# A change to a kernel

A Trainium2 kernel in raw Bass for eight cores. Each change is traced through the code before it is run; then its result is given, and at the end why.

## The inputs

From the reference program:

~~~python
D_MODEL = 1024
BATCH = 1
SEQ = 1024
DEPTH = 1
CHUNK = 64
WINDOW = 128
WIN_CHUNKS = WINDOW // CHUNK
HEAD_DIM = 64
N_Q_HEADS = 8
N_KV_HEADS = 2
Q_PER_KV = N_Q_HEADS // N_KV_HEADS
ATTN_WIDTH = N_Q_HEADS * HEAD_DIM
KV_WIDTH = N_KV_HEADS * HEAD_DIM
ROPE_THETA = 10000.0
CONV_WIDTH = D_MODEL // 2
CONV_K = 3
D_FF = 2816
FFN_RES = 0.5
ALPHA = (2.0 * DEPTH) ** 0.25
BETA = (8.0 * DEPTH) ** -0.25
LN_EPS = 1e-5
N_COND = 9
MAX_OFFSET = 1 << 14
SPLIT_Q = ATTN_WIDTH
SPLIT_K = SPLIT_Q + KV_WIDTH
SPLIT_V = SPLIT_K + KV_WIDTH
SPLIT_CB = SPLIT_V + CONV_WIDTH
SPLIT_CC = SPLIT_CB + CONV_WIDTH
SPLIT_CX = SPLIT_CC + CONV_WIDTH
SPLIT_GA = SPLIT_CX + D_MODEL
IN_WIDTH = SPLIT_GA + D_MODEL
kernel_name = "hybrid_swa_shortconv_macaron_encoder"
~~~

The reference program's inputs, by name, type and shape, before any split over the cores:

~~~text
x: float32 [1, 1024, 1024]
c: float32 [1, 1024]
positions: int32 [1, 1024]
w_cond: float32 [1, 1024, 9216]
b_cond: float32 [1, 9216]
ffn1_w1: float32 [1, 1024, 2816]
ffn1_w3: float32 [1, 1024, 2816]
ffn1_w2: float32 [1, 2816, 1024]
ln1_g: float32 [1, 1024]
ln1_b: float32 [1, 1024]
w_in: float32 [1, 1024, 4352]
attn_sinks: float32 [1, 8]
conv_w: float32 [1, 3, 512]
w_branch_attn: float32 [1, 512, 1024]
w_branch_conv: float32 [1, 512, 1024]
w_out: float32 [1, 1024, 1024]
ln2_g: float32 [1, 1024]
ln2_b: float32 [1, 1024]
ffn2_w1: float32 [1, 1024, 2816]
ffn2_w3: float32 [1, 1024, 2816]
ffn2_w2: float32 [1, 2816, 1024]
ln3_g: float32 [1, 1024]
ln3_b: float32 [1, 1024]
~~~

## The kernel

This version passes the check below. Parts that the changes do not touch are left out, as marked.

~~~python
from contextlib import ExitStack
import concourse.bass as bass
from concourse import mybir
import numpy as np
F32 = mybir.dt.float32
F32R = mybir.dt.float32r
I32 = mybir.dt.int32
ALU = mybir.AluOpType
ACT = mybir.ActivationFunctionType
AX = mybir.AxisListType
P = 128
CORES = 8
D = 1024
SEQ = 1024
TOK = SEQ // CORES
CHUNK = 64
HALO = CHUNK
KEYS = HALO + TOK
BAND = 2 * CHUNK
KD = D // P
D_FF = 2816
HEAD_DIM = 64
Q_HEADS = 8
KV_HEADS = 2
GROUP = Q_HEADS // KV_HEADS
ATTN_WIDTH = Q_HEADS * HEAD_DIM
CONV_WIDTH = D // 2
CONV_TILES = CONV_WIDTH // P
CONV_K = 3
N_COND = 9
ALPHA = 2.0 ** 0.25
FFN_RES = 0.5
LN_EPS = 1e-5
SCALE = HEAD_DIM ** -0.5
MASKED = -3.0e38
ROPE_THETA = 10000.0
ROPE_HALF = HEAD_DIM // 2
UNIT = 2048
NB = 512
RAW_SLOTS = 9
WARM_UP = 4
SPLIT_SLOTS = 4
AHEAD = 2
FF_CHUNKS = [NB] * (D_FF // NB) + [D_FF % NB]
N_CHUNKS = len(FF_CHUNKS)
TOGETHER = [2, 1]
def ffn_units(first, together):
    gate, up, down, at = [], [], [], first
    def take(chunk):
        nonlocal at
        n = D * FF_CHUNKS[chunk] // (P * UNIT)
        at += n
        return list(range(at - n, at))
    for j in range(N_CHUNKS):
        gate.append(take(j))
        up.append(take(j))
        if j == together - 1:
            units = list(range(first, at))
            for i in range(together):
                gate[i], up[i] = units[2 * i::2 * together], units[2 * i + 1::2 * together]
        if j == together:
            down += [take(i) for i in range(together)]
        elif j > together:
            down.append(take(j - 1))
    down.append(take(N_CHUNKS - 1))
    return gate, up, down, at
GATE1, UP1, DOWN1, at_ = ffn_units(0, TOGETHER[0])
FFN1_UNITS = at_
MIX_PARTS = [("q", 2), ("gate_b", 2), ("kv", 1), ("gate_c", 2), ("conv_x", 2), ("ma0", 2),
             ("ma1", 2), ("mc0", 2), ("mc1", 2), ("a0", 1), ("c0", 1), ("a1", 1), ("c1", 1),
             ("out", 4)]
MIX = {}
for name_, n_ in MIX_PARTS:
    MIX[name_] = list(range(at_, at_ + n_))
    at_ += n_
MIX_END = at_
GATE2, UP2, DOWN2, N_WEIGHTS = ffn_units(MIX_END, TOGETHER[1])
FFN = [(GATE1, UP1, DOWN1), (GATE2, UP2, DOWN2)]
PLAIN_PARTS = ["q", "gate_b", "ma0", "ma1", "mc0"]
PLAIN = {w for p in PLAIN_PARTS for w in MIX[p]} | {GATE2[0][0], UP2[0][0]}
TAIL = [N_WEIGHTS - 2, N_WEIGHTS - 1]
TAIL_PIECES = [(0, 0, 256), (0, 256, 512), (1, 0, 512), (0, 512, 768), (0, 768, 1024),
               (1, 512, 768), (1, 768, 1024)]
PLAIN |= set(TAIL)
SPLIT = [w for w in range(N_WEIGHTS) if w not in PLAIN]
SPLIT_NO = {w: i for i, w in enumerate(SPLIT)}
N_COND_UNITS = N_COND * KD // 2
def cond_blocks(c):
    if c < KD:
        return [(1, c), (0, c)]
    v, m = divmod(c - KD, KD // 2)
    return [(2 + v, 2 * m), (2 + v, 2 * m + 1)]
N_START = 4 * TOGETHER[0]
START = [("cond", 0), ("cond", 1), ("weight", 0), ("weight", 1), ("cond", 2), ("cond", 3),
         ("weight", 2), ("weight", 3), ("cond", 4), ("cond", 5), ("weight", 4), ("weight", 5),
         ("cond", 6), ("weight", 6), ("weight", 7), ("cond", 7)]
def stream_order():
    order, c = list(START), KD
    after = {}
    with_ffn = 14
    for i in range(with_ffn):
        after[N_START + 2 + i * (FFN1_UNITS - N_START - 2) // with_ffn] = 1
    for part, n in (("gate_c", 0), ("gate_c", 1), ("conv_x", 0), ("conv_x", 1), ("ma0", 0),
                    ("ma0", 1), ("ma1", 0), ("mc0", 0), ("mc1", 0), ("q", 1)):
        after[MIX[part][n]] = 1
    after[UP2[1][1]], after[UP2[3][1]], after[DOWN2[4][0]] = 1, 1, 2
    for w in range(N_START, N_WEIGHTS):
        order.append(("weight", w))
        for _ in range(after.get(w, 0)):
# ... lines 110 to 113 left out
STREAM = stream_order()
PLACE = {u: s for s, u in enumerate(STREAM)}
N_ROWS = 6
T_BCOND = 0
T_LN = T_BCOND + N_COND * KD
T_CONV = T_LN + N_ROWS * KD
T_SINK = T_CONV + CONV_K * CONV_TILES
T_INV = T_SINK + Q_HEADS
T_EPS = T_INV + ROPE_HALF
T_HASHALO = T_EPS + 1
T_MASK = T_HASHALO + 1
T_EYE = T_MASK + 1
T_ALL = T_EYE + P
TWO_PI = 2.0 * np.pi
# ... lines 128 to 130 left out
ROUND = float(1.5 * 2.0 ** 23)
PI_BELOW = float(np.nextafter(np.float32(np.pi), np.float32(0)))
Y = 4
YH = 6
Y_PARTS = [[(0, 512, Y), (512, 1024, Y + 1)], [(0, 512, Y), (512, 768, Y + 1), (768, 1024, 7)]]
GATE_BANK = [[0, 4] + [0] * (N_CHUNKS - 2), [2] * N_CHUNKS]
UP_BANK = [[2, 6] + [2] * (N_CHUNKS - 2), [3] * N_CHUNKS]
TURN_BANK = [UP_BANK[0], [6] * N_CHUNKS]
SCORE_BANK = [4, 6]
WARM_BANK = 6
ROW_BANK = [0, 2, 0, 2, 2, 0]
C_BANK, X_BANK, XH_BANK = 6, 4, 6
FIRST_TILES = [[(k, 0, part) for k in range(4) for part in range(2)]
# ... lines 144 to 148 left out
GATE_ROW_CHUNK = [4, N_CHUNKS - 1]
GROW_BANK = [0, 5, 0]
RESIDUAL_CHUNKS = [2, 3]
def encoder_block(nc, stream, c_row, x_t, x_main, x_halo, table, pos, out):
    with ExitStack() as ctx:
        def sem(name):
            return ctx.enter_context(nc.semaphore(name))
        at = [nc.sbuf_base + (-nc.sbuf_base) % 32]
        def place(name, shape, dt=F32, offset=None):
            size = 4 * int(np.prod(shape[1:]))
            size += (-size) % 32
            if offset is None:
                offset = at[0]
                at[0] += size
            t = nc.alloc_sbuf_tensor_at(name, shape, dt, offset=offset)
            return t, offset + size
        raw, _ = place("raw", [P, RAW_SLOTS, UNIT])
        w_hi, _ = place("w_hi", [P, SPLIT_SLOTS, UNIT], F32R)
        w_lo, _ = place("w_lo", [P, RAW_SLOTS, UNIT], F32R, nc.sbuf_base + (-nc.sbuf_base) % 32)
        h_a, _ = place("h_a", [P, KD, 2 * P], F32R)
        h_b, _ = place("h_b", [P, KD, P], F32R)
        h_full, _ = place("h_full", [P, KD, KEYS])
        silu_c, _ = place("silu_c", [P, D])
        xm, _ = place("xm", [P, D])
        pre, _ = place("pre", [P, D])
        ln_rows, _ = place("ln_rows", [P, N_ROWS, D])
        grow, _ = place("grow", [P, D])
        tab, _ = place("tab", [P, T_ALL])
        pos_i, _ = place("pos_i", [P, 2], I32)
        pos_f, _ = place("pos_f", [P, 2])
        mod, _ = place("mod", [P, N_COND, KD])
        base, _ = place("base", [P, 2, KD])
        coef0, _ = place("coef0", [P, 2, KD])
        coef, _ = place("coef", [P, 2, 2, KD])
        gcol, _ = place("gcol", [P, KD])
        gate_col, _ = place("gate_col", [P, 3, KD])
        stats, _ = place("stats", [P, 2, 6 * len(Y_PARTS[1])])
        mv, _ = place("mv", [P, 2, 2])
        std, _ = place("std", [P, 2, 1])
        rstd, _ = place("rstd", [P, 2, 1])
        ang, _ = place("ang", [P, 2, ROPE_HALF])
        turn, _ = place("turn", [P, 2, ROPE_HALF])
        turns, _ = place("turns", [P, 2, ROPE_HALF])
        cos_t, _ = place("cos_t", [P, 2, ROPE_HALF])
        sin_t, _ = place("sin_t", [P, 2, ROPE_HALF])
        nsin_t, _ = place("nsin_t", [P, 2, ROPE_HALF])
        soft, _ = place("soft", [P, 6, Q_HEADS])
        warm, _ = place("warm", [P, 1])
        ones, _ = place("ones", [P, P])
# ... lines 198 to 207 left out
        hi_start, _ = place("hi_start", [P, SPLIT_SLOTS, UNIT], F32R, ffn_end)
# ... lines 209 to 221 left out
        gc_at = o
        gate_c, o = place("gate_c", [P, CONV_WIDTH], F32, o)
        gc_s, o = place("gc_s", [HALO, CONV_WIDTH], F32, o)
        gch_at = o
# ... lines 226 to 229 left out
        gate_b, o = place("gate_b", [P, CONV_WIDTH], F32, o)
        u_t, o = place("u_t", [P, CONV_TILES, CONV_K - 1 + TOK], F32, o)
        c_t, o = place("c_t", [P, CONV_TILES, TOK], F32, o)
        cv_a, o = place("cv_a", [P, CONV_TILES, P], F32R, o)
        cv_b, o = place("cv_b", [P, CONV_TILES, P], F32R, o)
        at_a, o = place("at_a", [P, GROUP, P], F32R, o)
        at_b, o = place("at_b", [P, GROUP, P], F32R, o)
        sig_a, o = place("sig_a", [P, D], F32, o)
        late = o
        xh, o = place("xh", [HALO, D], F32, late)
        pre_h, o = place("pre_h", [HALO, D], F32, o)
        y_s, o = place("y_s", [HALO, D], F32, o)
        end = o
        prob, o = place("prob", [P, Q_HEADS, BAND], F32, late)
        prob_t, o = place("prob_t", [P, Q_HEADS, P], F32, o)
        mg_t, o = place("mg_t", [P, NB], F32, o)
        end = max(end, o)
        sig_c, _ = place("sig_c", [P, D], F32, t2_at)
        mg_a, _ = place("mg_a", [P, KD, P], F32R, gc_at)
        mg_b, _ = place("mg_b", [P, KD, P], F32R, gch_at)
        mg, _ = place("mg", [P, D], F32, late)
        g_t, o = place("g_t", [P, 2 * len(TAIL), P], F32, ffn_end)
        assert end <= nc.sbuf_usable_end, (end, nc.sbuf_usable_end)
        ps = ctx.enter_context(nc.psum_tensor("ps", [P, 8, NB], F32))
        def hi_tile(w):
            i = SPLIT_NO[w]
            if SPLIT_SLOTS <= i < N_START:
                return hi_start[:, i - SPLIT_SLOTS, :]
            return w_hi[:, i % SPLIT_SLOTS, :]
        eye = tab[:, T_EYE:T_EYE + P]
        eye_h = tab[0:HALO, T_EYE:T_EYE + HALO]
        has_halo = tab[:, T_HASHALO:T_HASHALO + 1]
        c_one = grow[0:1, :]
        xh_first = pre[0:HALO, :]
        raw_in = [sem(f"raw_in{i}") for i in range(RAW_SLOTS)]
        tab_in, c_in = sem("tab_in"), sem("c_in")
        xm_in, xh_in, pos_in = sem("xm_in"), sem("xh_in"), sem("pos_in")
        ones_made, c_spread, x_turned, xt_read, xh_kept = (
            sem("ones_made"), sem("c_spread"), sem("x_turned"), sem("xt_read"), sem("xh_kept"))
        tail_in = [sem(f"tail_in{i}") for i in range(len(TAIL_PIECES))]
        stored = sem("stored")
        hi_done, lo_done, cond_done, unit_mm = (sem("hi_done"), sem("lo_done"), sem("cond_done"),
                                                sem("unit_mm"))
        silu_c_done = sem("silu_c_done")
# ... lines 274 to 283 left out
        varh_done, stdh_done, xnh_done, xnh_turned = (sem("varh_done"), sem("stdh_done"),
                                                      sem("xnh_done"), sem("xnh_turned"))
        hh_made, hh_ready = sem("hh_made"), sem("hh_ready")
        angles_done, trig_done = sem("angles_done"), sem("trig_done")
        q_roped, k_roped, kh_roped, v_read, kv_moved, v_halo = (
            sem("q_roped"), sem("k_roped"), sem("kh_roped"), sem("v_read"), sem("kv_moved"),
            sem("v_halo"))
        qk_turned, qk_read, scores_mm, max_done, exp_done, sums_done, prob_done = (
            sem("qk_turned"), sem("qk_read"), sem("scores_mm"), sem("max_done"),
            sem("exp_done"), sem("sums_done"), sem("prob_done"))
        prob_turned, probt_read, av_mm, at_hi, at_ready = (
            sem("prob_turned"), sem("probt_read"), sem("av_mm"), sem("at_hi"), sem("at_ready"))
        gc_read, gc_moved, cx_moved, u_done, uh_done, gb_read = (
            sem("gc_read"), sem("gc_moved"), sem("cx_moved"), sem("u_done"), sem("uh_done"),
            sem("gb_read"))
        u_turned, ut_read, tap_done, conv_done, cv_hi, cv_ready = (
            sem("u_turned"), sem("ut_read"), sem("tap_done"), sem("conv_done"), sem("cv_hi"),
            sem("cv_ready"))
        sig_done, mg_done, mg_turned, mg_hi, mg_ready = (
            sem("sig_done"), sem("mg_done"), sem("mg_turned"), sem("mg_hi"), sem("mg_ready"))
        y_ready, out_part = sem("y_ready"), sem("out_part")
        dve_step = sem("dve_step")
        block = ctx.enter_context(nc.Block())
        @block.sync
        def _(sp):
            def slot_free(s):
                if s >= RAW_SLOTS:
                    kind, n = STREAM[s - RAW_SLOTS]
                    if kind == "weight":
                        sp.wait_ge(unit_mm, n + 1)
                    else:
                        sp.wait_ge(cond_done, 2 * n + 2)
            def load_unit(s):
                slot_free(s)
                sp.dma_start(raw[:, s % RAW_SLOTS, :], stream[s]).then_inc(raw_in[s % RAW_SLOTS], 16)
            sp.dma_start(c_one, c_row).then_inc(c_in, 16)
            sp.dma_start(tab[:, :], table).then_inc(tab_in, 16)
            for s in range(len(STREAM) - len(TAIL)):
                load_unit(s)
                if s == 0:
                    sp.dma_start(xm[:, :], x_main).then_inc(xm_in, 16)
                    sp.dma_start(xh_first, x_halo).then_inc(xh_in, 16)
            def tail_columns(t, lo, hi):
                return t.rearrange("p (t d) -> p t d", d=D)[:, :, lo:hi]
            for w in TAIL:
                slot_free(PLACE[("weight", w)])
            for piece, (i, lo, hi) in enumerate(TAIL_PIECES):
                s = PLACE[("weight", TAIL[i])]
                sp.dma_start(tail_columns(raw[:, s % RAW_SLOTS, :], lo, hi),
                             tail_columns(stream[s], lo, hi)).then_inc(tail_in[piece], 16)
            for n in range(2):
                cols = slice(n * NB, (n + 1) * NB)
                sp.wait_ge(y_ready, n + 1)
                sp.dma_start(out[:, cols], xm[:, cols]).then_inc(stored, 16)
            sp.wait_ge(stored, 32)
        @block.tensor
        def _(pe):
            def products(dst, a, b, hi, lo, first, last):
                pe.matmul(dst, a, hi, start=first, stop=False)
                pe.matmul(dst, b, hi, start=False, stop=False)
                return pe.matmul(dst, a, lo, start=False, stop=last)
            def halo_products(dst, a, hi, lo, first, last):
                pe.matmul(dst, a, hi, start=first, stop=False)
                return pe.matmul(dst, a, lo, start=False, stop=last)
            def split_parts(w, cols):
                return (hi_tile(w)[:, cols],
                        w_lo[:, PLACE[("weight", w)] % RAW_SLOTS, cols])
            def plain_tile(w, kk, bank, k):
                s = PLACE[("weight", w)]
                slot = s % RAW_SLOTS
                if kk == 0:
                    pe.wait_ge(raw_in[slot], 16 * (s // RAW_SLOTS + 1))
                mm = pe.matmul(ps[:, bank, :], h_full[:, k, 0:P],
                               raw[:, slot, kk * NB:(kk + 1) * NB], start=(k == 0),
                               stop=(k == KD - 1))
                if kk == UNIT // NB - 1:
                    mm.then_inc(unit_mm, 1)
            def unit_tile(units, i, kk, bank, width, a, b, halo):
                w, depth = units[i], UNIT // width
                k = i * depth + kk
                if kk == 0:
                    pe.wait_ge(lo_done, SPLIT_NO[w] + 1)
                first, last = k == 0, k == len(units) * depth - 1
                hi, lo = split_parts(w, slice(kk * width, (kk + 1) * width))
                mm = products(ps[:, bank, 0:width], a[:, k, 0:P], b[:, k, :], hi, lo, first, last)
                if halo is not None:
                    mm = halo_products(ps[:, halo, 0:width], a[:, k, P:2 * P], hi, lo, first, last)
                if kk == depth - 1:
                    mm.then_inc(unit_mm, 1)
            def project(units, bank, width, a=h_a, b=h_b, halo=None, between=None):
                for i in range(len(units)):
                    for kk in range(UNIT // width):
                        unit_tile(units, i, kk, bank, width, a, b, halo)
                    if i == 0 and between is not None:
                        between()
            def project_plain(units, bank, ready=None):
                depth = UNIT // NB
                for i, w in enumerate(units):
                    for kk in range(depth):
                        if ready is not None:
                            ready(i * depth + kk)
                        plain_tile(w, kk, bank, i * depth + kk)
            def project_own(units, bank):
                for i, w in enumerate(units):
                    for kk in range(UNIT // NB):
                        if w in PLAIN:
                            plain_tile(w, kk, bank, i * (UNIT // NB) + kk)
                        else:
                            unit_tile(units, i, kk, bank, NB, h_a, h_b, None)
            def turn_g(f, j):
                pe.wait_ge(g_done, f * N_CHUNKS + j + 1)
                if f == 0:
                    pe.wait_ge(gh_done, j + 1)
                for t in range(FF_CHUNKS[j] // P):
                    cols = slice(t * P, (t + 1) * P)
                    mm = pe.transpose(ps[:, TURN_BANK[f][j], cols], g[:, cols], eye)
                if f == 0:
                    for t in range(FF_CHUNKS[j] // P):
                        mm = pe.transpose(ps[:, TURN_BANK[f][j] + 1, t * HALO:(t + 1) * HALO],
                                          g_h[:, t * P:(t + 1) * P], eye_h)
                mm.then_inc(g_turned, 1)
            def down_unit(f, j, i, own=True, halo=True):
                w = FFN[f][2][j][i]
                pe.wait_ge(g_ready, f * N_CHUNKS + j + 1)
                pe.wait_ge(lo_done, SPLIT_NO[w] + 1)
                final = w == FFN[f][2][-1][-1]
                for n, (c0, c1, bank) in enumerate(Y_PARTS[f]):
# ... lines 411 to 424 left out
            def tail_piece(piece):
                i, lo, hi = TAIL_PIECES[piece]
                s = PLACE[("weight", TAIL[i])]
                c0, bank = next((c0, bank) for c0, c1, bank in Y_PARTS[1] if c0 <= lo < c1)
                pe.wait_ge(g_ready, 2 * N_CHUNKS - 1 + i)
                pe.wait_ge(tail_in[piece], 16)
                for t in range(2):
                    mm = pe.matmul(ps[:, bank, lo - c0:hi - c0], g_t[:, 2 * i + t, :],
                                   raw[:, s % RAW_SLOTS, t * D + lo:t * D + hi],
                                   start=False, stop=(i == 1 and t == 1))
                return mm
            def last_downs():
                tail_piece(0)
                tail_piece(1)
                tail_piece(2).then_inc(y_half, 1)
                gate_half_row(1)
                tail_piece(3)
                tail_piece(4)
                tail_piece(5).then_inc(y_half, 1)
                tail_piece(6).then_inc(y_half, 1)
            def row(bank, col):
                for k in range(KD):
                    mm = pe.transpose(ps[:, bank + k // 4, (k % 4) * P:(k % 4 + 1) * P],
                                      col[:, k:k + 1].broadcast_to([P, P]), eye)
                return mm
            def gate_row(i):
                pe.wait_ge(gate_made, i + 1)
                row(GROW_BANK[i], gate_col[:, i, :]).then_inc(grow_mm, 1)
            def gate_half_row(n):
                pe.wait_ge(gate_made, 3 + n)
                for k in range(4):
                    mm = pe.transpose(ps[:, GROW_BANK[2] + n, k * P:(k + 1) * P],
                                      gate_col[:, 2, 4 * n + k:4 * n + k + 1].broadcast_to([P, P]),
                                      eye)
                mm.then_inc(grow_mm, 1)
            def ln_row(r):
                row(ROW_BANK[r], tab[:, T_LN + r * KD:T_LN + (r + 1) * KD]).then_inc(rows_mm, 1)
            def ffn(f, ready):
                gate, up, down = FFN[f]
                done, first = f * N_CHUNKS, TOGETHER[f]
                def halo(bank):
                    return bank + 1 if f == 0 else None
# ... lines 467 to 474 left out
                for j in range(first, N_CHUNKS):
                    last = j - 1 if j > first else 0
                    pe.wait_ge(silu_done, done + last + 1)
                    if f == 0:
                        pe.wait_ge(gate_sum, last + 1)
                        if j == GATE_ROW_CHUNK[f] + 1:
                            pe.wait_ge(grow_ready, 1)
# ... lines 482 to 484 left out
                    if j == first == 2:
                        turn_g(f, 1)
                    pe.wait_ge(g_done, done + last + 1)
                    if f == 0:
                        pe.wait_ge(g_ready, last + 1)
                    bank = UP_BANK[f][j]
                    project(up[j], bank, FF_CHUNKS[j], halo=halo(bank))
# ... lines 492 to 518 left out
            def keep_warm(times):
                for _ in range(times):
                    pe.matmul(ps[:, WARM_BANK, :], eye, silu_c[:, 0:NB], start=True, stop=True)
            def turn_norm(i):
                pe.wait_ge(xn_done, i + 1)
                for k in range(KD):
                    mm = pe.transpose(ps[:, k // 4, (k % 4) * P:(k % 4 + 1) * P],
                                      pre[:, k * P:(k + 1) * P], eye)
                    if k % 4 == 3:
                        mm.then_inc(xn_turned, 1)
# ... lines 529 to 620 left out
            mm.then_inc(av_mm, 1)
            project_own(MIX["mc1"], 4)
            gate_row(1)
            pe.wait_ge(sig_done, 2)
            pe.wait_ge(at_ready, 1)
            project(MIX["a0"], 7, NB, at_a, at_b)
            pe.wait_ge(cv_ready, 1)
            project(MIX["c0"], 1, NB, cv_a, cv_b)
            project(MIX["a1"], 2, NB, at_a, at_b)
            def turn_merged(n, bank):
                pe.wait_ge(mg_done, n + 1)
                for i in range(4):
                    k = 4 * n + i
                    mm = pe.transpose(ps[:, bank, i * P:(i + 1) * P], mg[:, k * P:(k + 1) * P], eye)
                mm.then_inc(mg_turned, 1)
            def out_unit(i):
                kh, n = divmod(i, 2)
                w = MIX["out"][i]
                pe.wait_ge(mg_ready, kh + 1)
                pe.wait_ge(lo_done, SPLIT_NO[w] + 1)
                for c0, c1, bank in Y_PARTS[1][:1] if n == 0 else Y_PARTS[1][1:]:
                    for kk in range(4):
                        hi, lo = split_parts(w, slice(kk * NB + c0 % NB, kk * NB + c0 % NB + c1 - c0))
                        mm = products(ps[:, bank, 0:c1 - c0], mg_a[:, 4 * kh + kk, :],
                                      mg_b[:, 4 * kh + kk, :], hi, lo, kh == 0 and kk == 0,
                                      kh == 1 and kk == 3)
                    if i == 3 and c1 < D:
                        mm.then_inc(out_part, 1)
                mm.then_inc(unit_mm, 1)
            pe.wait_ge(sig_done, 3)
            turn_merged(0, 0)
            project(MIX["c1"], 3, NB, cv_a, cv_b)
            pe.wait_ge(sig_done, 4)
            pe.wait_ge(grow_ready, 2)
            out_unit(0)
            turn_merged(1, 6)
            out_unit(1)
            out_unit(2)
            out_unit(3)
            keep_warm(3)
            turn_norm(1)
            ready = {**{k: (h_made, 2 * KD + k + 1) for k in range(KD // 2)},
                     **{k: (h_ready, KD + KD // 2 + k // 2 + 1) for k in range(KD // 2, KD)}}
            ffn(1, lambda k: pe.wait_ge(*ready[k]))
        @block.scalar
        def _(act):
            split = 0
            def highs(upto):
                nonlocal split
                while split < len(SPLIT) and SPLIT[split] < upto:
                    s = PLACE[("weight", SPLIT[split])]
                    act.wait_ge(raw_in[s % RAW_SLOTS], 16 * (s // RAW_SLOTS + 1))
                    if split >= N_START:
                        before = split - (SPLIT_SLOTS if split >= N_START + SPLIT_SLOTS else N_START)
                        act.wait_ge(unit_mm, SPLIT[before] + 1)
                    act.activation(hi_tile(SPLIT[split]), raw[:, s % RAW_SLOTS, :], ACT.Copy)\
                        .then_inc(hi_done, 1)
                    split += 1
            def copy(dst, src):
                return act.activation(dst, src, ACT.Copy)
            def read_g(f, j):
                n, b = FF_CHUNKS[j] // P, TURN_BANK[f][j]
# ... lines 683 to 692 left out
                if f == 0:
                    hi = copy(g_a[:, j % 2, 0:n, P:P + HALO],
                              ps[:, b + 1, 0:n * HALO].rearrange("p (t c) -> p t c", c=HALO))
                hi.then_inc(g_hi, 1)
            def silu_gate(f, j):
                done, n, b = f * N_CHUNKS + j, FF_CHUNKS[j], GATE_BANK[f][j]
                act.wait_ge(unit_mm, FFN[f][0][j][-1] + 1)
                if done:
                    act.wait_ge(g_done, done)
                act.activation(sil[:, 0:n], ps[:, b, 0:n], ACT.Silu).then_inc(silu_done, 1)
                if f == 0:
                    if j:
                        act.wait_ge(silu_h_done, j)
                    copy(gate_h[:, 0:n], ps[HALO:P, b + 1, 0:n]).then_inc(gate_moved, 1)
            def silu_halo(j):
                n = FF_CHUNKS[j]
                act.wait_ge(gate_sum, j + 1)
                if j:
                    act.wait_ge(gh_done, j)
                act.activation(sil_h[:, 0:n], gate_h[:, 0:n], ACT.Silu).then_inc(silu_h_done, 1)
                act.wait_ge(unit_mm, UP1[j][-1] + 1)
                copy(up_h[:, 0:n], ps[HALO:P, UP_BANK[0][j] + 1, 0:n]).then_inc(up_moved, 1)
            def read_gate_row(i):
                act.wait_ge(grow_mm, i + 1)
                b = GROW_BANK[i]
                copy(grow[:, :].rearrange("p (b n) -> p b n", b=2), ps[:, b:b + 2, :])\
                    .then_inc(grow_ready, 1)
            def read_half_row(n):
                act.wait_ge(grow_mm, 3 + n)
                copy(grow[:, n * NB:(n + 1) * NB], ps[:, GROW_BANK[2] + n, :]).then_inc(grow_ready, 1)
            def ffn(f):
                gate, up, down = FFN[f]
# ... lines 725 to 757 left out
                highs(down[-1][-1] + 1 + AHEAD)
            def root(i, rows, var, done, std_sem):
                act.wait_ge(var, done)
                act.activation(std[rows, i, :], mv[rows, i, 1:2], ACT.Sqrt, bias=tab[rows, T_EPS:T_EPS + 1])\
                    .then_inc(std_sem, 1)
            def load_root_table():
                act.activation(warm[:, :], tab[:, T_EPS:T_EPS + 1], ACT.Sqrt)
            def modulate(i):
                act.wait_ge(coef_done, KD + i + 1)
                for k in range(KD):
                    act.wait_ge(xn_turned, 2 * i + k // 4 + 1)
                    act.activation(h_full[:, k, 0:P], ps[:, k // 4, (k % 4) * P:(k % 4 + 1) * P],
                                   ACT.Identity, bias=coef[:, i, 1, k:k + 1],
                                   scale=coef[:, i, 0, k:k + 1]).then_inc(h_made, 1)
# ... lines 772 to 775 left out
            def read_row(r):
                act.wait_ge(rows_mm, r + 1)
                b = ROW_BANK[r]
                copy(ln_rows[:, r, :].rearrange("p (b n) -> p b n", b=2), ps[:, b:b + 2, :])\
                    .then_inc(rows_read, 1)
            def first_input(k):
                act.wait_ge(coef_done, k + 1)
                act.activation(h_full[:, k, :], h_full[:, k, :], ACT.Identity,
                               bias=coef0[:, 0, k:k + 1], scale=coef0[:, 1, k:k + 1])\
                    .then_inc(h_made, 1)
                act.wait_ge(h_made, k + 1)
                copy(h_a[:, k, 0:KEYS], h_full[:, k, :]).then_inc(h_hi, 1)
            read_row(0)
            read_row(1)
# ... lines 790 to 820 left out
            act.wait_ge(unit_mm, MIX["gate_b"][-1] + 1)
            copy(gate_b[:, :], ps[:, 0, :]).then_inc(gb_read, 1)
            highs(MIX["kv"][-1] + 1 + AHEAD)
            act.wait_ge(unit_mm, MIX["kv"][-1] + 1)
            copy(kv_s[:, :], ps[HALO:P, 6, 0:2 * P]).then_inc(kv_moved, 1)
            act.wait_ge(k_roped, 1)
            copy(v_m[:, :], ps[:, 4, P:2 * P])
            copy(v_band[HALO:P, :], ps[0:CHUNK, 4, P:2 * P]).then_inc(v_read, 1)
            highs(MIX["gate_c"][-1] + 1 + AHEAD)
            act.wait_ge(unit_mm, MIX["gate_c"][-1] + 1)
            copy(gc_s[:, :], ps[HALO:P, 7, :]).then_inc(gc_moved, 1)
            copy(gate_c[:, :], ps[:, 5, :]).then_inc(gc_read, 1)
            act.wait_ge(qk_turned, 1)
            copy(q_t[:, :, :], ps[:, 1, :].rearrange("p (j t) -> p j t", j=GROUP))
            copy(k_t[:, HALO:KEYS], ps[:, 2, 0:P])
            copy(k_t[:, 0:HALO], ps[:, 2, P:P + HALO]).then_inc(qk_read, 1)
            highs(MIX["conv_x"][-1] + 1 + AHEAD)
            act.wait_ge(unit_mm, MIX["conv_x"][-1] + 1)
            copy(cx_s[:, :], ps[HALO:P, 0, :]).then_inc(cx_moved, 1)
            act.wait_ge(max_done, 1)
            for h in range(Q_HEADS):
# ... lines 842 to 858 left out
            scaled.then_inc(prob_done, 1)
            def sigmoid(dst, n, part, bank):
                act.wait_ge(unit_mm, MIX[part][-1] + 1)
                act.activation(dst[:, n * NB:(n + 1) * NB], ps[:, bank, :], ACT.Sigmoid)\
                    .then_inc(sig_done, 1)
            sigmoid(sig_a, 0, "ma0", 1)
            highs(MIX["mc0"][0] + 1)
            act.wait_ge(conv_done, 1)
            copy(cv_a[:, :, :], c_t[:, :, :]).then_inc(cv_hi, 1)
            act.wait_ge(prob_turned, 1)
            copy(prob_t[:, :, :].rearrange("p (b h) t -> p b (h t)", b=2), ps[:, 5:7, :])\
                .then_inc(probt_read, 1)
            sigmoid(sig_a, 1, "ma1", 7)
            highs(MIX["c0"][-1] + 1)
            act.wait_ge(av_mm, 1)
            copy(at_a[:, :, :], ps[:, 3, :].rearrange("p (j t) -> p j t", j=GROUP))\
                .then_inc(at_hi, 1)
            highs(MIX["a1"][-1] + 1)
            sigmoid(sig_c, 0, "mc0", 0)
            highs(MIX["c1"][-1] + 1)
            sigmoid(sig_c, 1, "mc1", 4)
            load_root_table()
            read_gate_row(1)
            def read_merged(n, bank):
                act.wait_ge(mg_turned, n + 1)
                copy(mg_a[:, 4 * n:4 * n + 4, :], ps[:, bank, :].rearrange("p (i t) -> p i t", i=4))\
                    .then_inc(mg_hi, 1)
            highs(MIX["a1"][-1] + 1 + AHEAD)
            read_merged(0, 0)
            highs(MIX["out"][0] + 1 + AHEAD)
            read_merged(1, 6)
            highs(MIX["out"][-1] + 1 + AHEAD)
            root(0, slice(0, P), var_done, 2, std_done)
            modulate(1)
            ffn(1)
            read_half_row(1)
            root(0, slice(0, P), var_done, 3, std_done)
        @block.gpsimd
        def _(pool):
            pool.memset(ones[0:1, :], 1.0).then_inc(ones_made, 1)
            pool.wait_ge(xh_in, 16)
            pool.wait_ge(unit_mm, N_START)
            pool.tensor_copy(xh[:, :], xh_first).then_inc(xh_kept, 1)
        @block.vector
        def _(dve):
            at_unit = len(START)
            step = 0
            def mark(ins):
                nonlocal step
                ins.then_inc(dve_step, 1)
                step += 1
                return step
            def after(n):
                dve.wait_ge(dve_step, n)
            def cond_unit(c):
                s = PLACE[("cond", c)]
                slot = s % RAW_SLOTS
                dve.wait_ge(raw_in[slot], 16 * (s // RAW_SLOTS + 1))
                for n, (v, k) in enumerate(cond_blocks(c)):
                    row = raw[:, slot, n * D:(n + 1) * D]
                    dve.scalar_tensor_tensor(out=row, in0=row, scalar=1.0, in1=silu_c[:, :],
                                             op0=ALU.mult, op1=ALU.mult,
                                             accum_out=mod[:, v, k:k + 1]).then_inc(cond_done, 1)
            def first_coef(k):
                dve.wait_ge(cond_done, 2 * k + 2)
                dve.tensor_tensor(coef0[:, :, k:k + 1], mod[:, 0:2, k:k + 1], base[:, :, k:k + 1],
                                  ALU.add).then_inc(coef_done, 1)
            def low(w):
                i, slot = SPLIT_NO[w], PLACE[("weight", w)] % RAW_SLOTS
                dve.wait_ge(hi_done, i + 1)
                dve.tensor_tensor(w_lo[:, slot, :], raw[:, slot, :],
                                  hi_tile(w).bitcast(F32), ALU.subtract)\
                    .then_inc(lo_done, 1)
            def lows(upto):
                nonlocal at_unit
                end = max([PLACE[("weight", w)] for w in range(min(upto, N_WEIGHTS))]) + 1
                while at_unit < end:
                    kind, n = STREAM[at_unit]
                    at_unit += 1
                    if kind == "cond":
                        cond_unit(n)
                    elif n in SPLIT_NO:
                        low(n)
            def split_first(k):
                dve.wait_ge(h_hi, k + 1)
                dve.tensor_tensor(h_b[:, k, :], h_full[:, k, 0:P], h_a[:, k, 0:P].bitcast(F32),
                                  ALU.subtract)
                dve.tensor_tensor(h_a[:, k, P + HALO:2 * P], h_full[:, k, P:KEYS],
                                  h_a[:, k, P:P + HALO].bitcast(F32), ALU.subtract)\
                    .then_inc(h_ready, 1)
            def sum_gate(j):
                n = FF_CHUNKS[j]
                dve.wait_ge(gate_moved, j + 1)
                dve.tensor_tensor(gate_h[:, 0:n], ps[0:HALO, GATE_BANK[0][j] + 1, 0:n], gate_h[:, 0:n],
                                  ALU.add).then_inc(gate_sum, 1)
            def gated(f, j):
                n, done = FF_CHUNKS[j], f * N_CHUNKS + j
                dve.wait_ge(silu_done, done + 1)
                dve.wait_ge(unit_mm, FFN[f][1][j][-1] + 1)
                if done:
                    dve.wait_ge(g_turned, done)
                dve.tensor_tensor(g[:, 0:n], sil[:, 0:n], ps[:, UP_BANK[f][j], 0:n], ALU.mult)\
                    .then_inc(g_done, 1)
# ... lines 962 to 969 left out
            def split_g(f, j):
# ... lines 971 to 977 left out
                if f == 0:
                    lo = dve.tensor_tensor(
                        g_a[:, s, 0:n, P + HALO:2 * P],
                        ps[:, b + 1, 0:n * HALO].rearrange("p (t c) -> p t c", c=HALO),
                        g_a[:, s, 0:n, P:P + HALO].bitcast(F32), ALU.subtract)
                lo.then_inc(g_ready, 1)
            def gate_column(i, factor, first=0, end=KD):
                v = (2, 5, 8)[i]
                dve.wait_ge(cond_done, v * KD + end)
                n = mark(dve.tensor_tensor(gate_col[:, i, first:end], mod[:, v, first:end],
                                           tab[:, T_BCOND + v * KD + first:T_BCOND + v * KD + end],
                                           ALU.add))
                after(n)
                dve.tensor_scalar(gate_col[:, i, first:end], gate_col[:, i, first:end], factor, None,
                                  ALU.mult).then_inc(gate_made, 1)
            def norm_coefs(i, blocks):
                sc, sh = (4, 3) if i == 0 else (7, 6)
                gain = tab[:, T_LN + 2 * i * KD:T_LN + (2 * i + 1) * KD]
                bias = tab[:, T_LN + (2 * i + 1) * KD:T_LN + (2 * i + 2) * KD]
                dve.wait_ge(cond_done, blocks)
                col = lambda v: tab[:, T_BCOND + v * KD:T_BCOND + (v + 1) * KD]
                n = mark(dve.tensor_tensor(gcol[:, :], mod[:, sc, :], col(sc), ALU.add))
                m = mark(dve.tensor_tensor(mod[:, sh, :], mod[:, sh, :], col(sh), ALU.add))
                after(n)
                n = mark(dve.tensor_scalar(gcol[:, :], gcol[:, :], 1.0, None, ALU.add))
                after(n)
                dve.tensor_tensor(coef[:, i, 0, :], gcol[:, :], gain, ALU.mult)
                n = mark(dve.tensor_tensor(coef[:, i, 1, :], gcol[:, :], bias, ALU.mult))
                after(n)
                dve.tensor_tensor(coef[:, i, 1, :], coef[:, i, 1, :], mod[:, sh, :], ALU.add)\
                    .then_inc(coef_done, 1)
# ... lines 1009 to 1044 left out
            def angles():
# ... lines 1046 to 1052 left out
                for quarter, dst in ((0.25, turn), (0.0, ang)):
# ... lines 1054 to 1074 left out
                    else:
                        last.then_inc(angles_done, 1)
            def norm_sums(parts):
                for n, (lo, hi, bank, gate, ready, count) in enumerate(parts):
                    cols = slice(lo, hi)
                    dve.wait_ge(grow_ready, gate)
                    dve.wait_ge(ready, count)
                    m = mark(dve.tensor_tensor(pre[:, cols], ps[:, bank, 0:hi - lo],
                                               grow[:, cols], ALU.mult))
                    after(m)
                    m = mark(dve.scalar_tensor_tensor(out=pre[:, cols], in0=xm[:, cols], scalar=ALPHA,
                                                      in1=pre[:, cols], op0=ALU.mult, op1=ALU.add))
                    after(m)
                    m = mark(dve.bn_stats(stats[:, 0, 6 * n:6 * n + 6], pre[:, cols]))
                after(m)
                dve.bn_aggr(mv[:, 0, :], stats[:, 0, 0:6 * len(parts)]).then_inc(var_done, 1)
            def norm_apply(i):
                dve.wait_ge(std_done, i + 1)
                m = mark(dve.reciprocal(rstd[:, 0, :], std[:, 0, :]))
                after(m)
                dve.tensor_scalar(pre[:, :], pre[:, :], mv[:, 0, 0:1], rstd[:, 0, :], ALU.subtract,
                                  ALU.mult).then_inc(xn_done, 1)
            def split_norm(i):
                for n in range(KD // 2):
                    ks = slice(2 * n, 2 * n + 2)
                    dve.wait_ge(h_made, KD * (i + 1) + 2 * n + 2)
                    m = mark(dve.tensor_copy(h_a[:, ks, 0:P], h_full[:, ks, 0:P]))
                    after(m)
                    dve.tensor_tensor(h_b[:, ks, :], h_full[:, ks, 0:P], h_a[:, ks, 0:P].bitcast(F32),
                                      ALU.subtract).then_inc(h_ready, 1)
            def residual(i, cols=slice(0, D)):
                dve.wait_ge(xn_done, i + 1)
                dve.wait_ge(rows_read, 2 * i + 2)
                m = mark(dve.tensor_tensor(xm[:, cols], pre[:, cols], ln_rows[:, 2 * i, cols],
                                           ALU.mult))
                after(m)
                mark(dve.tensor_tensor(xm[:, cols], xm[:, cols], ln_rows[:, 2 * i + 1, cols], ALU.add))
            def rope(src, dst, rows, t, heads, done):
                n = rows.stop
                halves = src.rearrange("p (h s d) -> p h s d", h=heads, s=2)
                a = t1[rows, 0:heads * HEAD_DIM].rearrange("p (h d) -> p h d", d=ROPE_HALF)
                b = t2[rows, 0:heads * HEAD_DIM].rearrange("p (h s d) -> p h s d", h=heads, s=2)
                def over(table, times):
                    return table[rows, t, :].unsqueeze(1).broadcast_to([n, times, ROPE_HALF])
# ... lines 1119 to 1124 left out
                dve.tensor_tensor(dst, t1[rows, 0:heads * HEAD_DIM], t2[rows, 0:heads * HEAD_DIM],
                                  ALU.add).then_inc(done, 1)
            dve.wait_ge(tab_in, 16)
            dve.tensor_copy(base[:, 0, :], tab[:, T_BCOND:T_BCOND + KD])
# ... lines 1129 to 1170 left out
            dve.tensor_scalar(pre_h[:, :], pre_h[:, :], mv[own, 1, 0:1], rstd[own, 1, :],
                              ALU.subtract, ALU.mult).then_inc(xnh_done, 1)
            split_norm(0)
            dve.wait_ge(unit_mm, MIX["q"][-1] + 1)
# ... lines 1175 to 1177 left out
            dve.tensor_tensor(h_a[:, :, P + HALO:2 * P], h_full[:, :, P:KEYS],
                              h_a[:, :, P:P + HALO].bitcast(F32), ALU.subtract).then_inc(hh_ready, 1)
            lows(MIX["gate_c"][0] + 1)
            rope(ps[:, 3, :], q_r[:, :], slice(0, P), 0, Q_HEADS, q_roped)
# ... lines 1182 to 1237 left out
            dve.wait_ge(cv_hi, 1)
            dve.tensor_tensor(cv_b[:, :, :], c_t[:, :, :], cv_a[:, :, :].bitcast(F32), ALU.subtract)\
                .then_inc(cv_ready, 1)
            gate_column(1, 1.0)
            residual(0)
            lows(MIX["c0"][-1] + 1)
            dve.wait_ge(at_hi, 1)
            dve.tensor_tensor(at_b[:, :, :], ps[:, 3, :].rearrange("p (j t) -> p j t", j=GROUP),
                              at_a[:, :, :].bitcast(F32), ALU.subtract).then_inc(at_ready, 1)
            def merge(n, a, a_bank, c, c_bank):
                cols = slice(n * NB, (n + 1) * NB)
                dve.wait_ge(sig_done, 3 + n)
                dve.wait_ge(unit_mm, MIX[a][-1] + 1)
                dve.tensor_tensor(mg[:, cols], sig_a[:, cols], ps[:, a_bank, :], ALU.mult)
                dve.wait_ge(unit_mm, MIX[c][-1] + 1)
                m = mark(dve.tensor_tensor(mg_t[:, :], sig_c[:, cols], ps[:, c_bank, :], ALU.mult))
                after(m)
                dve.tensor_tensor(mg[:, cols], mg[:, cols], mg_t[:, :], ALU.add).then_inc(mg_done, 1)
            def split_merged(n, bank):
                dve.wait_ge(mg_hi, n + 1)
                dve.tensor_tensor(mg_b[:, 4 * n:4 * n + 4, :],
                                  ps[:, bank, :].rearrange("p (i t) -> p i t", i=4),
                                  mg_a[:, 4 * n:4 * n + 4, :].bitcast(F32), ALU.subtract).then_inc(mg_ready, 1)
            lows(MIX["c1"][-1] + 1)
            merge(0, "a0", 7, "c0", 1)
            lows(MIX["out"][0] + 1)
            split_merged(0, 0)
            merge(1, "a1", 2, "c1", 3)
            lows(MIX["out"][1] + 1)
            split_merged(1, 6)
            norm_coefs(1, 64)
            lows(MIX["out"][-1] + 1 + AHEAD)
            norm_sums([(*part, 2, *ready) for part, ready in
                       zip(Y_PARTS[1], ((unit_mm, MIX["out"][2] + 1), (out_part, 1),
                                        (unit_mm, MIX["out"][3] + 1)))])
            norm_apply(1)
            split_norm(1)
            ffn(1)
            norm_sums([(lo, hi, bank, 3 + lo // NB, y_half, 3 + n)
                       for n, (lo, hi, bank) in enumerate(Y_PARTS[1])])
            dve.wait_ge(var_done, 3)
            for cols in halves:
                dve.scalar_tensor_tensor(out=pre[:, cols], in0=pre[:, cols], scalar=mv[:, 0, 0:1],
                                         in1=ln_rows[:, 4, cols], op0=ALU.subtract, op1=ALU.mult)
            dve.wait_ge(std_done, 3)
            m = mark(dve.reciprocal(rstd[:, 0, :], std[:, 0, :]))
            after(m)
            for cols in halves:
                dve.scalar_tensor_tensor(out=xm[:, cols], in0=pre[:, cols], scalar=rstd[:, 0, :],
                                         in1=ln_rows[:, 5, cols], op0=ALU.mult, op1=ALU.add)\
                    .then_inc(y_ready, 1)
def tiles(w, width):
    depth = UNIT // width
    w = w.reshape(-1, depth, P, w.shape[1] // width, width)
    return w.transpose(3, 0, 2, 1, 4).reshape(w.shape[3], -1, P, UNIT)
def ffn_weights(w1, w3, w2, together):
    whole = NB * (D_FF // NB)
    def chunks(w):
        return list(tiles(w[:, :whole], NB)) + list(tiles(w[:, whole:], D_FF - whole))
# ... lines 1297 to 1320 left out
def kernel(**inputs):
# ... lines 1322 to 1336 left out
    def columns(v):
        return v.reshape(-1, P).T
# ... lines 1339 to 1342 left out
    for core in range(CORES):
# ... lines 1344 to 1346 left out
        table = np.concatenate(
            [columns(w["b_cond"])] + [columns(w[n]) for n in ("ln1_g", "ln1_b", "ln2_g", "ln2_b",
                                                                "ln3_g", "ln3_b")]
            + [columns(w["conv_w"]), np.tile(w["attn_sinks"], (P, 1)), np.tile(freq, (P, 1)),
# ... lines 1351 to 1361 left out
    args = [nc.dram_tensor(n, v.shape, mybir.dt.from_np(v.dtype), kind="ExternalInput").ap()
            for n, v in in_maps[0].items()]
    out = nc.dram_tensor("out", (TOK, D), F32, kind="ExternalOutput").ap()
# ... lines 1365 to 1368 left out
~~~

## The check

Each version is built for the chip and then run in the instruction-level simulator with its race detector on. The run must end, and the outputs must be finite and agree with the reference within bounds. A version can fail by a data race, a semaphore race, a deadlock, NaN or inf, wrong values, a read of memory that it has not written, or a refusal by the build. The simulator fills memory that was never written with NaN and refuses most reads of bytes that still belong to an earlier tile. The race detector takes semaphore waits and drains, with what follows from them, as order. Queue order serves between TensorE's matmuls and transposes, except in the row-tile case below; on another engine it does not order a compute instruction's write after an earlier compute instruction's read, whatever the distance. It also counts as data races, when nothing orders them, two engines on one PSUM bank and 32-partition quadrant, reads included; two matmuls from different row tiles of one tiling mode into one bank and quadrant; and two Pool instructions in which different Q7 cores both read or both write the same 16 partitions, the cores being counted from each operand's start partition. A wait on an engine's compute instruction covers its earlier compute instructions. Most reads of SBUF or PSUM bytes last written under another tensor's name are refused, padding included.

## Change 1, to the kernel above

~~~diff
--- before.py
+++ after.py
@@ -81,7 +81,7 @@
 TAIL = [N_WEIGHTS - 2, N_WEIGHTS - 1]
 TAIL_PIECES = [(0, 0, 256), (0, 256, 512), (1, 0, 512), (0, 512, 768), (0, 768, 1024),
                (1, 512, 768), (1, 768, 1024)]
-PLAIN |= set(TAIL)
+PLAIN |= set(TAIL) | set(MIX["out"][2:])
 SPLIT = [w for w in range(N_WEIGHTS) if w not in PLAIN]
 SPLIT_NO = {w: i for i, w in enumerate(SPLIT)}
 N_COND_UNITS = N_COND * KD // 2
@@ -245,8 +245,10 @@
         mg_t, o = place("mg_t", [P, NB], F32, o)
         end = max(end, o)
         sig_c, _ = place("sig_c", [P, D], F32, t2_at)
-        mg_a, _ = place("mg_a", [P, KD, P], F32R, gc_at)
-        mg_b, _ = place("mg_b", [P, KD, P], F32R, gch_at)
+        mg_a, o = place("mg_a", [P, KD // 2, P], F32R, gc_at)
+        mg_b, o = place("mg_b", [P, KD // 2, P], F32R, o)
+        merged_t, o = place("merged_t", [P, KD // 2, P], F32, o)
+        assert o <= late
         mg, _ = place("mg", [P, D], F32, late)
         g_t, o = place("g_t", [P, 2 * len(TAIL), P], F32, ffn_end)
         assert end <= nc.sbuf_usable_end, (end, nc.sbuf_usable_end)
@@ -636,14 +638,22 @@
             def out_unit(i):
                 kh, n = divmod(i, 2)
                 w = MIX["out"][i]
+                s = PLACE[("weight", w)]
+                slot = s % RAW_SLOTS
                 pe.wait_ge(mg_ready, kh + 1)
-                pe.wait_ge(lo_done, SPLIT_NO[w] + 1)
+                if kh == 0:
+                    pe.wait_ge(lo_done, SPLIT_NO[w] + 1)
+                else:
+                    pe.wait_ge(raw_in[slot], 16 * (s // RAW_SLOTS + 1))
                 for c0, c1, bank in Y_PARTS[1][:1] if n == 0 else Y_PARTS[1][1:]:
                     for kk in range(4):
-                        hi, lo = split_parts(w, slice(kk * NB + c0 % NB, kk * NB + c0 % NB + c1 - c0))
-                        mm = products(ps[:, bank, 0:c1 - c0], mg_a[:, 4 * kh + kk, :],
-                                      mg_b[:, 4 * kh + kk, :], hi, lo, kh == 0 and kk == 0,
-                                      kh == 1 and kk == 3)
+                        cols = slice(kk * NB + c0 % NB, kk * NB + c0 % NB + c1 - c0)
+                        if kh == 0:
+                            mm = products(ps[:, bank, 0:c1 - c0], mg_a[:, kk, :], mg_b[:, kk, :],
+                                          *split_parts(w, cols), kk == 0, False)
+                        else:
+                            mm = pe.matmul(ps[:, bank, 0:c1 - c0], merged_t[:, kk, :],
+                                           raw[:, slot, cols], start=False, stop=(kk == 3))
                     if i == 3 and c1 < D:
                         mm.then_inc(out_part, 1)
                 mm.then_inc(unit_mm, 1)
@@ -879,14 +889,14 @@
             sigmoid(sig_c, 1, "mc1", 4)
             load_root_table()
             read_gate_row(1)
-            def read_merged(n, bank):
+            def read_merged(dst, n, bank, done):
                 act.wait_ge(mg_turned, n + 1)
-                copy(mg_a[:, 4 * n:4 * n + 4, :], ps[:, bank, :].rearrange("p (i t) -> p i t", i=4))\
-                    .then_inc(mg_hi, 1)
+                copy(dst[:, :, :], ps[:, bank, :].rearrange("p (i t) -> p i t", i=4)).then_inc(done, 1)
             highs(MIX["a1"][-1] + 1 + AHEAD)
-            read_merged(0, 0)
+            read_merged(mg_a, 0, 0, mg_hi)
             highs(MIX["out"][0] + 1 + AHEAD)
-            read_merged(1, 6)
+            act.wait_ge(mg_ready, 1)
+            read_merged(merged_t, 1, 6, mg_ready)
             highs(MIX["out"][-1] + 1 + AHEAD)
             root(0, slice(0, P), var_done, 2, std_done)
             modulate(1)
@@ -1253,18 +1263,14 @@
                 m = mark(dve.tensor_tensor(mg_t[:, :], sig_c[:, cols], ps[:, c_bank, :], ALU.mult))
                 after(m)
                 dve.tensor_tensor(mg[:, cols], mg[:, cols], mg_t[:, :], ALU.add).then_inc(mg_done, 1)
-            def split_merged(n, bank):
-                dve.wait_ge(mg_hi, n + 1)
-                dve.tensor_tensor(mg_b[:, 4 * n:4 * n + 4, :],
-                                  ps[:, bank, :].rearrange("p (i t) -> p i t", i=4),
-                                  mg_a[:, 4 * n:4 * n + 4, :].bitcast(F32), ALU.subtract).then_inc(mg_ready, 1)
             lows(MIX["c1"][-1] + 1)
             merge(0, "a0", 7, "c0", 1)
             lows(MIX["out"][0] + 1)
-            split_merged(0, 0)
+            dve.wait_ge(mg_hi, 1)
+            dve.tensor_tensor(mg_b[:, :, :], ps[:, 0, :].rearrange("p (i t) -> p i t", i=4),
+                              mg_a[:, :, :].bitcast(F32), ALU.subtract).then_inc(mg_ready, 1)
             merge(1, "a1", 2, "c1", 3)
             lows(MIX["out"][1] + 1)
-            split_merged(1, 6)
             norm_coefs(1, 64)
             lows(MIX["out"][-1] + 1 + AHEAD)
             norm_sums([(*part, 2, *ready) for part, ready in
~~~

### Trace

**Step 1. The hunks in order.**
- Hunk 1: `MIX["out"][2:]` joins `PLAIN`. `SPLIT` and `SPLIT_NO` shrink by two and later split indices move.
- Hunk 2: `mg_a` and `mg_b` are halved to `[P, 4, P]`. New `merged_t` (F32) is placed behind them, under an assert.
- Hunk 3: `out_unit` keeps three products for kh = 0. For kh = 1 it uses one F32 matmul from `raw`, waiting on `raw_in`.
- Hunk 4: `read_merged` takes a destination and a semaphore. ACT waits on `mg_ready` ≥ 1, then itself increments `mg_ready`.
- Hunk 5: DVE loses `split_merged`. The first half is inlined on bank 0, the second (bank 6, `mg_hi` ≥ 2) is gone.

**Step 2. Renumbered splits.** Call `MIX_END` E, so out = E-4..E-1. A 512-wide chunk takes 1024·512/(128·2048) = 2 units. With `TOGETHER[1]` = 1, `GATE2[0]` = [E, E+2] and `UP2[0]` = [E+1, E+3]. E and E+1 are plain. The split list near the change is a0, c0, a1, c1, E-4, E-3, E+2, E+3. Does `highs` still protect `w_hi`? The slot is `i % 4` and the guard is `unit_mm` for `SPLIT[split - 4]`: E-4 waits for a0, E-3 for c0, E+2 for a1, E+3 for c1. Owner and guard match, and every such unit is consumed earlier on PE. Indices 0 to 11 lie far before E-2, so `hi_start` is unaffected. Closed by `before = split - (SPLIT_SLOTS if ...)`.

**Step 3. Counts of highs and lows.** `highs(MIX["a1"][-1] + 1 + AHEAD)`: a1 = E-6, so the bound is E-3 and E-4 is included. `highs(MIX["out"][0] + 1 + AHEAD)` has bound E-1; it does E-3 and skips plain E-2. The last one has bound E+2 and finds nothing. DVE's `lows(MIX["out"][0] + 1)` does E-4, and `lows(MIX["out"][1] + 1)` does E-3, whose high is issued before ACT's new wait. `elif n in SPLIT_NO` skips E-2 and E-1. Cond units remain in stream order, so `norm_coefs(1, 64)` sees the same count. The ffn body is partly left out; its printed lookups go through `SPLIT_NO`, which is consistent.

**Step 4. Who writes `raw` for E-2 and E-1?** `w_lo` lies on the same bytes as `raw`. Could PE read bytes last written as `w_lo`? `load_unit` writes the full slot under the name `raw`, and `low` no longer runs for these units. PE waits `raw_in[slot]` ≥ 16·(s // 9 + 1). The Trainium skill's DMA page says only the full increment means that all data landed; this wait asks for it. The slot's next load waits `unit_mm` ≥ n+1, raised by the last matmul of `out_unit`. So no later DMA can feed this wait or overwrite live bytes. Closed.

**Step 5. Placement.** `gate_c` takes 2048 bytes at `gc_at`, `gc_s` 2048, then `gch_at` = `gc_at` + 4096. Now `mg_a` covers +0..2048, `mg_b` +2048..4096, `merged_t` +4096..6144. The old pair covered +0..8192, so the footprint only shrinks. The assert holds: `late` lies behind that range plus other tensors. `end` was already computed before `o` is reused.

**Step 6. Is `mg_b` now written too early over `gc_s`?** Its DVE write follows `mg_hi` ≥ 1, from ACT after `mg_turned` ≥ 1, from PE after `mg_done` ≥ 1. That chain covers all DVE work up to `merge(0)`, ACT's own copies into `gc_s`, and earlier PE work. `merged_t` follows `mg_turned` ≥ 2, which covers DVE through `merge(1)`. Old `mg_b[0:4]` was written at these bytes under the weaker first chain. Closed.

**Step 7. `mg_ready` with two producers.** Can ACT's increment satisfy a wait for 1? ACT executes `act.wait_ge(mg_ready, 1)` before the copy that increments it. DVE increments only once. Value 1 is always DVE's, value 2 always ACT's. PE waits 1, 1, 2, 2. No ambiguity.

**Step 8. Deadlock.** ACT's `read_merged(mg_a, 0, 0, mg_hi)` needs `turn_merged(0, 0)`, which needs `merge(0)`. DVE then splits and raises `mg_ready` to 1. PE runs `out_unit(0)` and waits `mg_done` ≥ 2 in `turn_merged(1, 6)`; DVE's `merge(1)` needs c1, already issued on PE. ACT copies bank 6 and `mg_ready` reaches 2. The chain closes.

**Step 9. Banks.** out_unit(0) and (2) write bank 4; (1) and (3) write banks 5 and 7. Bank 4 was freed by `sig_done` ≥ 4, and banks 5 and 6 by `grow_ready` ≥ 2. Bank 7, read by `merge(0)`, was freed by `mg_ready` ≥ 1. Bank 6 is now read by ACT alone; `keep_warm(3)` rewrites it after PE passed `mg_ready` ≥ 2, raised by that read. Bank 0, split by DVE, is rewritten in `turn_norm(1)` behind `xn_done` ≥ 2. Banks 2 and 3 of `merge(1)` are covered by the same later DVE increments.

**Step 10. Accumulation and values.** kh = 0 starts with `kk == 0`, once in each of banks 4, 5 and 7; the kh = 1 matmuls use `start=False`. The Trainium skill's PSUM page says that one accumulates where the bits are set; all 128 partitions and the same columns were written before. The other writes between these, such as bank 6, clear only their own bank. `merged_t[:, kk]` holds transpose k = 4 + kk, matching the old `4 * kh + kk`. The `cols` slice equals the one used for the split parts; for bank 7 it is kk·512 + 256..512. Both operands are F32, as in `plain_tile`, and N ≤ 512. Is the dropped low product missed? No: F32 operands carry whole values. The weight layout on the host is unchanged in the diff.

**Step 11. The lost DVE wait on `mg_hi` ≥ 2.** What followed it? `norm_coefs(1, 64)` touches `gcol`, `mod` and `coef`, whose earlier users precede `mg_done` 1 or go through `after`. `norm_sums` writes `pre` after waiting for `unit_mm` ≥ out[2]+1, and PE reached that only after `mg_ready` ≥ 2. `mg_t`, rewritten in `merge(1)`, is still behind the retained `mg_hi` ≥ 1, which covers its reader in `merge(0)`. Bank 4 is read after `out_unit(2)`, bank 5 after `out_part`, bank 7 after `out_unit(3)`; these increments remain.

**Step 12. Weighing.** No fault was found. The riskiest new access is PE reading `raw` for E-2 and E-1 on bytes shared with `w_lo`; it is closed by `pe.wait_ge(raw_in[slot], 16 * (s // RAW_SLOTS + 1))` with `slot_free`. The next is `mg_ready` with two producers, closed by `act.wait_ge(mg_ready, 1)`. The version is expected to pass; what remains is the partly hidden ffn code.

Verdict before the run: it passes the check (chance of passing: 92 in 100).

### Result

The version passed the check.

## Why change 1 passed

A near version failed with a data race:

~~~text
PsumBankConflict: PSUM bank conflict (core 0): DVE READ(ps) and the earlier Activation READ(ps) both use PSUM bank 6, partitions 0-31, and nothing orders them: the earlier instruction is Activation instruction #177 and engine DVE is only synchronized with Activation instructions through #176.
Prior Instruction I-2713 : ACT Activation out=[dt.float32@merged_t_125_set:[[512, 128], [1, 512]]] in=[dt.float32@ps_set+3072:[[4096, 128], [1, 512]], 0, 1, 0] func=ActivationFunctionType.Copy  update:S[mg_copied]++1
[cut]
~~~

From that version to this one (the hunks that bear on the fault; 6 others are left out):

~~~diff
--- before.py
+++ after.py
@@ -896,14 +890,12 @@
             load_root_table()
             read_gate_row(1)
-            def read_merged(n, bank):
+            def read_merged(dst, n, bank, done):
                 act.wait_ge(mg_turned, n + 1)
-                copy(mg_a[:, 4 * n:4 * n + 4, :], ps[:, bank, :].rearrange("p (i t) -> p i t", i=4))\
-                    .then_inc(mg_hi, 1)
+                copy(dst[:, :, :], ps[:, bank, :].rearrange("p (i t) -> p i t", i=4)).then_inc(done, 1)
             highs(MIX["a1"][-1] + 1 + AHEAD)
-            read_merged(0, 0)
+            read_merged(mg_a, 0, 0, mg_hi)
             highs(MIX["out"][0] + 1 + AHEAD)
-            read_merged(1, 6)
-            copy(merged_t[:, :, :], ps[:, 6, :].rearrange("p (i t) -> p i t", i=4))\
-                .then_inc(mg_copied, 1)
+            act.wait_ge(mg_ready, 1)
+            read_merged(merged_t, 1, 6, mg_ready)
             highs(MIX["out"][-1] + 1 + AHEAD)
             root(0, slice(0, P), var_done, 2, std_done)
@@ -1272,16 +1264,12 @@
                 after(m)
                 dve.tensor_tensor(mg[:, cols], mg[:, cols], mg_t[:, :], ALU.add).then_inc(mg_done, 1)
-            def split_merged(n, bank):
-                dve.wait_ge(mg_hi, n + 1)
-                dve.tensor_tensor(mg_b[:, 4 * n:4 * n + 4, :],
-                                  ps[:, bank, :].rearrange("p (i t) -> p i t", i=4),
-                                  mg_a[:, 4 * n:4 * n + 4, :].bitcast(F32), ALU.subtract).then_inc(mg_ready, 1)
             lows(MIX["c1"][-1] + 1)
             merge(0, "a0", 7, "c0", 1)
             lows(MIX["out"][0] + 1)
-            split_merged(0, 0)
+            dve.wait_ge(mg_hi, 1)
+            dve.tensor_tensor(mg_b[:, :, :], ps[:, 0, :].rearrange("p (i t) -> p i t", i=4),
+                              mg_a[:, :, :].bitcast(F32), ALU.subtract).then_inc(mg_ready, 1)
             merge(1, "a1", 2, "c1", 3)
             lows(MIX["out"][1] + 1)
-            split_merged(1, 6)
             norm_coefs(1, 64)
             lows(MIX["out"][-1] + 1 + AHEAD)
~~~

The easiest place to break was bank 6, where the second merged half is turned. It now has one reader on one engine: `read_merged(merged_t, 1, 6, mg_ready)`. Of the two turned halves, DVE reads only the one in bank 0, behind `dve.wait_ge(mg_hi, 1)`.

The near version's ACT read bank 6 twice: `read_merged(1, 6)`, whose copy raised `mg_hi`, then the copy into `merged_t`, which raised `mg_copied`. DVE ran `split_merged(1, 6)` after `mg_hi` ≥ 2. The message names Activation #177, out `merged_t`, in `ps_set+3072` (6 · 512, bank 6), with DVE synchronized only through #176, likely the first copy. The wait for `mg_hi` ≥ 2 did not cover the second copy, and by the message nothing else ordered the two readers.

The message states the deciding rule, and the Trainium skill's PSUM page agrees: two engines on one bank and quadrant need order, reads included.

PE rewrites bank 6 in `keep_warm(3)` only after `pe.wait_ge(mg_ready, kh + 1)` asked for 2. ACT gives that second count with its bank 6 copy, and `act.wait_ge(mg_ready, 1)` keeps value 1 for DVE's `mg_b`.

The new plain units E-2 and E-1 are read behind the full `raw_in` count, and no `low` runs on them. Whether a chip run is clean was not run.

The trace in hindsight. The forecast was right. Step 9 decided it with "Bank 6 is now read by ACT alone"; step 7 closed the shared semaphore and step 4 the `raw` reads. The recount agrees: `mg_a`, `mg_b` and `merged_t` take 2048 bytes each, 6144 against the old 8192; `mg_ready` counts 1 from DVE and 2 from ACT; PE waits 1, 1, 2, 2. Step 3 rested partly on the left-out ffn body, and step 10 on host weight code that is not fully printed. The pass settles both doubts for the simulator. Step 12 ranked the `raw` read as riskiest, while the near run shows that bank 6 was the tighter place.

To carry over. When a PSUM result gets a new copy for another operand form, list every engine that reads that bank, and check that a wait covers the last read of one engine before the first read of the other.
